# A change to a kernel

A Trainium2 kernel in Tile for eight cores. Each change is traced through the code before it is run; then its result is given, and at the end why.

## The inputs

From the reference program:

~~~python
D_MODEL = 1024
BATCH = 1
SEQ = 1024
DEPTH = 1
N_MEM = 256
DN_HEADS = 4
DN_HEAD_DIM = 128
DN_CONV = 4
DN_CHUNK = 64
SA_HEADS = 4
SA_HEAD_DIM = 64
SA_KV_RANK = 128
IDX_HEADS = 8
IDX_DIM = 64
IDX_TOPK_MAX = 256
QBLOCK = 128
MEM_HEADS = 4
MEM_HEAD_DIM = 64
DN_WIDTH = DN_HEADS * DN_HEAD_DIM
SA_WIDTH = SA_HEADS * SA_HEAD_DIM
MEM_WIDTH = MEM_HEADS * MEM_HEAD_DIM
MIX_WIDTH = DN_WIDTH + SA_WIDTH + MEM_WIDTH
IN_SPLITS = (
    DN_WIDTH, DN_WIDTH, DN_WIDTH, DN_WIDTH, DN_HEADS, DN_HEADS,
    SA_WIDTH, SA_KV_RANK, SA_WIDTH, IDX_HEADS * IDX_DIM, IDX_DIM, IDX_HEADS,
    MEM_WIDTH, MEM_WIDTH,
)
IN_WIDTH = sum(IN_SPLITS)
DEEPNORM_ALPHA = (2.0 * DEPTH) ** 0.25
DEEPNORM_BETA = (8.0 * DEPTH) ** -0.25
LN_EPS = 1e-5
RMS_EPS = 1e-6
kernel_name = 'hybrid_deltanet_dsa_memory_deepnorm'
_drawn_inputs = setup_float32
def setup_float32(seed: int = 0) -> dict:
    key = jax.random.key(0)
    ks = jax.random.split(key, 14)
    nrm = jax.random.normal
    x = nrm(ks[0], (BATCH, SEQ, D_MODEL), jnp.float32)
    mem = nrm(ks[1], (BATCH, N_MEM, D_MODEL), jnp.float32)
    w_in = nrm(ks[2], (DEPTH, D_MODEL, IN_WIDTH), jnp.float32) * D_MODEL ** -0.5
    v0 = 2 * DN_WIDTH
    w_in = w_in.at[:, :, v0:v0 + DN_WIDTH].multiply(DEEPNORM_BETA)
    conv_w = nrm(ks[3], (DEPTH, DN_CONV, 3 * DN_WIDTH), jnp.float32) * DN_CONV ** -0.5
    dn_a_log = jnp.log(jax.random.uniform(ks[4], (DEPTH, DN_HEADS), jnp.float32, 1.0, 16.0))
    dt = jnp.exp(jax.random.uniform(ks[5], (DEPTH, DN_HEADS), jnp.float32,
                                    float(np.log(1e-3)), float(np.log(1e-1))))
    dn_dt_bias = dt + jnp.log(-jnp.expm1(-dt))
    dn_norm_w = 1.0 + 0.02 * nrm(ks[6], (DEPTH, DN_HEAD_DIM), jnp.float32)
    kv_norm_w = 1.0 + 0.02 * nrm(ks[7], (DEPTH, SA_KV_RANK), jnp.float32)
    w_uk = nrm(ks[8], (DEPTH, SA_HEADS, SA_KV_RANK, SA_HEAD_DIM), jnp.float32) * SA_KV_RANK ** -0.5
    w_uv = nrm(ks[9], (DEPTH, SA_HEADS, SA_KV_RANK, SA_HEAD_DIM), jnp.float32) * (SA_KV_RANK ** -0.5 * DEEPNORM_BETA)
    w_mem_kv = nrm(ks[10], (DEPTH, D_MODEL, 2 * MEM_WIDTH), jnp.float32) * D_MODEL ** -0.5
    w_mem_kv = w_mem_kv.at[:, :, MEM_WIDTH:].multiply(DEEPNORM_BETA)
    w_out = nrm(ks[11], (DEPTH, MIX_WIDTH, D_MODEL), jnp.float32) * (MIX_WIDTH ** -0.5 * DEEPNORM_BETA)
    ln_g = 1.0 + 0.02 * nrm(ks[12], (DEPTH, D_MODEL), jnp.float32)
    ln_b = 0.02 * nrm(ks[13], (DEPTH, D_MODEL), jnp.float32)
    return {'x': x, 'mem': mem, 'w_in': w_in, 'conv_w': conv_w, 'dn_a_log': dn_a_log,
            'dn_dt_bias': dn_dt_bias, 'dn_norm_w': dn_norm_w, 'kv_norm_w': kv_norm_w,
            'w_uk': w_uk, 'w_uv': w_uv, 'w_mem_kv': w_mem_kv, 'w_out': w_out,
            'ln_g': ln_g, 'ln_b': ln_b}
def setup_float32(seed=0):
    import zlib
    import numpy as np
    out = dict(_drawn_inputs(seed))
    spreads = {}
    factors = {'mem': 6.608,
     'dn_a_log': 2.915,
     'dn_norm_w': 59.472,
     'kv_norm_w': 26.665,
     'w_uk': 2.796,
     'w_mem_kv': 5.886,
     'ln_g': 8.359,
     'ln_b': 7.939}
    for name, (base, spread) in spreads.items():
        noise = np.random.default_rng([zlib.crc32(name.encode()), seed]).standard_normal(out[name].shape)
        drawn = base * np.exp(spread * noise) if base else spread * noise
        out[name] = __import__('jax').numpy.asarray(drawn.astype(out[name].dtype))
    for name, factor in factors.items():
        out[name] = (out[name] * factor).astype(out[name].dtype)
    return out
def setup_inputs():
    return {k: jnp.asarray(v).astype(jnp.bfloat16) for k, v in setup_float32(0).items()}
~~~

## The kernel

This version passes the check below. Parts that the changes do not touch are left out, as marked.

~~~python
import math
import ml_dtypes
import numpy as np
import concourse.bass as bass
from concourse import mybir
F32 = mybir.dt.float32
BF = mybir.dt.bfloat16
FP16 = mybir.dt.float16
A = mybir.AluOpType
AF = mybir.ActivationFunctionType
AX = mybir.AxisListType
GROUPS = [list(range(8))]
ALPHA = 2.0 ** 0.25
NIT = 12
BIS_LO = 2.0 ** -7
def input_shard_spec():
    return {}
def _consts():
    i = np.arange(128)
    ident = np.eye(128, dtype=np.float32)
    ones = np.ones((128, 128), np.float32)
    masks = []
# ... lines 23 to 27 left out
    cb = np.concatenate([ident, ones] + masks, 1).astype(ml_dtypes.bfloat16)
    maskT = np.where(i[None, :] >= i[:, None], 0.0, -1e30).astype(np.float32)
    cols = np.zeros((128, 16), np.float32)
# ... lines 31 to 51 left out
    pc = np.zeros((8, 128, 4), np.float32)
# ... lines 53 to 56 left out
def kernel(tc, ins, outs):
    nc = tc.nc
    V, S, G, T = nc.vector, nc.scalar, nc.gpsimd, nc.tensor
# ... lines 60 to 62 left out
    d_cb = nc.inline_tensor(cb_h, name="c_cb")
# ... lines 64 to 66 left out
    d_pc = nc.inline_tensor(pc_h, name="c_pc")
    pid = nc.partition_id()
    h = pid // 2
    half = pid % 2
    last = {}
    def mm(tile, out_ap, lhsT, rhs, start=True, stop=True):
        ins_ = T.matmul(out_ap, lhsT=lhsT, rhs=rhs, start=start, stop=stop)
        _chain(tile, ins_)
        return ins_
    def tr(tile, out_ap, in_ap, ident):
        ins_ = T.transpose(out_ap, in_ap, ident)
        _chain(tile, ins_)
        return ins_
    NOSYNC = mybir.DependencyInfo(mybir.DependencyClass.NoSync, mybir.DependencyReason.DATA)
    SYNC = mybir.DependencyInfo(mybir.DependencyClass.Sync, mybir.DependencyReason.DATA)
    def after(a, b, kind=NOSYNC):
        tc.add_manual_dep(a.ins, b.ins.name, kind, reason="order")
    phase = {"pre": None, "members": []}
    def new_phase(name):
        pre = S.preload_act_table_set(name)
        for m in phase["members"]:
            after(pre, m)
        phase["pre"], phase["members"] = pre, []
    def act(out_ap, in_ap, func, **kw):
        ins_ = S.activation(out_ap, in_ap, func, **kw)
        if func in (AF.Exp, AF.Ln, AF.Tanh):
            after(ins_, phase["pre"])
            phase["members"].append(ins_)
        return ins_
    def _chain(tile, ins_):
        prev = last.get(id(tile))
        if prev is not None:
            tc.add_manual_dep(
                ins_.ins, prev[1].ins.name,
                mybir.DependencyInfo(mybir.DependencyClass.NoSync, mybir.DependencyReason.DATA),
                reason="order in bank",
            )
        last[id(tile)] = (tile, ins_)
    with tc.sbuf_pool(name="sb", bufs=1) as sb, tc.psum_pool(name="pp", bufs=1) as pp:
        def st(shape, dt, name):
            return sb.tile(shape, dt, name=name)
        def ps(dt=F32, cols=None):
            cols = cols or (512 if dt == F32 else 1024)
            return pp.tile([128, cols], dt, name="ps", tag="ps", bufs=3)
        def big():
            return pp.tile([128, 1024], F32, name="big", tag="big", bufs=2)
        new_phase("natural_log_exp_and_others")
        cb = st([128, 9 * 128], BF, "cb")
        cf = st([128, 272], F32, "cf")
        xo = st([128, 1024], BF, "xo")
        xh = sb.tile([128, 4, 1024], BF, name="xh", tag="B8a", bufs=1)
        xhalo = st([3, 1024], BF, "xhalo")
        win = w_in[0].rearrange("(kt p) n -> p kt n", p=128)
        wc = st([128, 8, 128], BF, "wc")
        wkw = st([128, 8, 72], BF, "wkw")
        nc.sync.dma_start(xo[0:64, :], x[0, bass.ds(pid * 64, 64), :])
        nc.scalar.dma_start(cb[:, 0:256], d_cb[:, 0:256])
        nc.sync.dma_start(xo[64:128, :], x[0, bass.ds(pid * 64 + 512, 64), :])
        nc.scalar.dma_start(wc[:], win[:, :, 2312:2440])
        nc.sync.dma_start(wkw[:], win[:, :, 3208:3280])
        kvw = st([128, 128], BF, "kvw")
        nc.scalar.dma_start(kvw[:], ins["kv_norm_w"][0:1, :].to_broadcast([128, 128]))
        xhv = x[0, bass.ds(half * 512, 512), :].rearrange("(t p) c -> p t c", p=128)
        nc.sync.dma_start(xh[:, 0:2, :], xhv[:, 0:2, :])
        nc.scalar.dma_start(cf[:], d_cf[:])
        nc.sync.dma_start(xh[:, 2:4, :], xhv[:, 2:4, :])
        nc.scalar.dma_start(xhalo[:], x[0, bass.ds(half * 509, 3), :])
        wbq = st([128, 8, 264], BF, "wbq")
        nc.scalar.dma_start(wbq[:], win[:, :, 2048:2312])
        pc = st([128, 4], F32, "pc")
        nc.scalar.dma_start(pc[:], d_pc[bass.ds(pid, 1), :, :].rearrange("o p c -> p (o c)"))
        cw = st([128, 3, 4], BF, "cw")
        cwv = ins["conv_w"][0].rearrange("j (b c) -> c b j", b=3)
        for b in range(3):
            nc.gpsimd.dma_start(cw[:, b, :], cwv[bass.ds(h * 128, 128), b, :])
        hsc = st([128, 4], BF, "hsc")
        nc.gpsimd.dma_start(hsc[:, 0:1], ins["dn_dt_bias"][0:1, bass.ds(h, 1)].to_broadcast([128, 1]))
        nc.gpsimd.dma_start(hsc[:, 1:2], ins["dn_a_log"][0:1, bass.ds(h, 1)].to_broadcast([128, 1]))
        nc.gpsimd.dma_start(hsc[:, 2:3], ins["dn_norm_w"].rearrange("o d -> d o"))
        wdn = sb.tile([128, 8, 4, 128], BF, name="wdn", tag="B8c", bufs=1)
        def load_wdn(b):
            return nc.sync.dma_start(wdn[:, :, b, :], w_in[0][:, bass.ds(h * 128 + 512 * b, 128)].rearrange("(kt p) n -> p kt n", p=128))
        load_wdn(1)
        load_wdn(0)
        ident = cb[:, 0:128]
        ones = cb[:, 128:256]
        lmask = [cb[:, 256 + 128 * i : 384 + 128 * i] for i in range(7)]
        maskT = cf[:, 0:128]
        identf = cf[:, 128:256]
        col = lambda i: cf[:, 256 + i : 257 + i]
        halfc = pc[:, 0:1]
        ident16 = st([128, 128], FP16, "ident16")
        V.tensor_copy(ident16[:], ident)
        wki = st([128, 8, 2, 64], BF, "wki")
        G.tensor_copy(wki[:], wkw[:, :, 0:64].unsqueeze(2).to_broadcast([128, 8, 2, 64]))
        qiT = st([128, 4, 2, 128], FP16, "qiT")
        G.memset(qiT[:], 0.0)
        wukT = st([128, 4, 128], BF, "wukT")
        G.memset(wukT[:], 0.0)
        xoT = st([128, 8, 128], BF, "xoT")
        p = ps(BF)
        for kt in range(8):
            tr(p, p[:, kt * 128 : kt * 128 + 128], xo[:, kt * 128 : kt * 128 + 128], ident)
        V.tensor_copy(xoT[:].rearrange("p a b -> p (a b)"), p[:])
        pay1 = st([128, 384], FP16, "pay1")
        all1 = st([128, 8, 384], FP16, "all1")
        wcol = st([128, 8], F32, "wcol")
        pc_ = ps()
        for kt in range(8):
            mm(pc_, pc_[:, 0:128], xoT[:, kt, :], wc[:, kt, :], kt == 0, kt == 7)
        for kt in range(8):
            mm(pc_, pc_[:, 128:136], xoT[:, kt, :], wkw[:, kt, 64:72], kt == 0, kt == 7)
        pk = ps()
        for kt in range(8):
            mm(pk, pk[:, 0:128], wki[:, kt, :, :].rearrange("p a b -> p (a b)"), xoT[:, kt, :], kt == 0, kt == 7)
        css = st([128, 4], F32, "css")
        cj = st([128, 128], F32, "cj")
        S.activation(cj[:], pc_[:, 0:128], AF.Square, accum_out=css[:, 0:1])
        act(css[:, 1:2], css[:, 0:1], AF.Ln, scale=1.0 / 128, bias=col(3))
        act(css[:, 2:3], css[:, 1:2], AF.Exp, scale=-0.5)
        V.scalar_tensor_tensor(pay1[:, 128:256], pc_[:, 0:128], css[:, 2:3], kvw[:], op0=A.mult, op1=A.mult)
        V.tensor_copy(wcol[:], pc_[:, 128:136])
        V.tensor_copy(pay1[:, 256:384], pk[:, 0:128])
        pct = ps(FP16)
        tr(pct, pct[:, 0:128], pay1[:, 128:256], ident16[:])
        V.tensor_copy(pay1[:, 0:128], pct[:, 0:128])
        with tc.collective(replica_groups=GROUPS, shared_outs=[all1[:]], sems=1, stream="ag1") as cc:
            inc = cc.remote_dma_broadcast_einops(all1[:], pay1[:], remote_sem=cc.sems[0], repeat="R p f -> S p R f")
            cc.wait_inc(cc.sems[0], 16, acquire=[all1[:]])
        xT = sb.tile([128, 8, 512], BF, name="xT", tag="B8d", bufs=1)
        for t in range(4):
            p = ps(BF)
            for kt in range(8):
                tr(p, p[:, kt * 128 : kt * 128 + 128], xh[:, t, kt * 128 : kt * 128 + 128], ident)
            src = p[:].rearrange("p (a b) -> p a b", a=8)
            if t % 2 == 0:
# ... lines 203 to 205 left out
        xhT = st([128, 8, 4], BF, "xhT")
        p = ps(BF)
        for kt in range(8):
            tr(p, p[:, kt * 4 : kt * 4 + 3], xhalo[:, kt * 128 : kt * 128 + 128], ident[0:3, 0:3])
        V.tensor_copy(xhT[:, :, 0:3], p[:, 0:32].rearrange("p (a b) -> p a b", a=8)[:, :, 0:3])
        wbr = sb.tile([128, 2, 8, 128], BF, name="wbr", tag="B4b", bufs=1)
# ... lines 212 to 214 left out
        for kt in range(8):
            mm(pb, pb[:], wbr[:, 0, kt, :], xT[:, kt, :], kt == 0, kt == 7)
        pa = ps()
        for kt in range(8):
# ... lines 219 to 223 left out
        g0 = sb.tile([128, 512], F32, name="g0", tag="T2", bufs=6)
        g1 = sb.tile([128, 512], F32, name="g1", tag="T2", bufs=6)
        g2 = sb.tile([128, 512], F32, name="g2", tag="T2", bufs=6)
# ... lines 227 to 243 left out
        dif = sb.tile([128, 512], F32, name="dif", tag="B2b", bufs=1)
# ... lines 245 to 247 left out
        E = st([128, 512], BF, "E")
# ... lines 249 to 252 left out
        gl = st([128, 4], F32, "gl")
        act(gl[:], glast, AF.Exp)
        gd0 = st([128, 4], F32, "gd0")
        V.tensor_tensor(gd0[:], glast, gcol[:], op=A.subtract)
        gdec = st([128, 4], F32, "gdec")
        act(gdec[:], gd0[:], AF.Exp)
        late = []
        wqi = sb.tile([128, 8, 512], BF, name="wqi", tag="B8b", bufs=1)
        wzs = st([128, 8, 256], BF, "wzs")
        late.append(nc.scalar.dma_start(wqi[:], win[:, :, 2696:3208]))
        late.append(load_wdn(2))
        late.append(load_wdn(3))
        mem = sb.tile([128, 2, 1024], BF, name="mem", tag="B4b", bufs=1)
        wqz = st([128, 8, 2, 64], BF, "wqz")
# ... lines 267 to 282 left out
        wo = st([128, 6, 1024], BF, "wo")
        late.append(nc.scalar.dma_start(wo[:], ins["w_out"][0, 0:768, :].rearrange("(kt p) n -> p kt n", p=128)))
        for l_ in late:
            after(l_, i_xT, SYNC)
        new_phase("exp_and_others")
        bt = sb.tile([128, 512], F32, name="bt", tag="T2", bufs=6)
        act(bt[:], pb[:], AF.Tanh, scale=0.5)
        beta = st([128, 512], BF, "beta")
        betah = st([128, 512], BF, "betah")
        V.tensor_scalar(beta[:], bt[:], 1.0, 0.5, op0=A.add, op1=A.mult)
        V.tensor_scalar(betah[:], bt[:], 1.0, 0.25, op0=A.add, op1=A.mult)
        cd = st([128, 12, 128], BF, "cd")
        G.tensor_tensor(
            cd[:], ident.unsqueeze(1).to_broadcast([128, 12, 128]),
            cw[:].rearrange("p a b -> p (a b)").unsqueeze(2).to_broadcast([128, 12, 128]), op=A.mult)
        hp = st([128, 3, 516], BF, "hp")
        ph = ps()
# ... lines 300 to 303 left out
        x2 = {}
        for b in (1, 0, 2):
# ... lines 306 to 312 left out
            th = sb.tile([128, 512], F32, name="th", tag="T2", bufs=6)
# ... lines 314 to 317 left out
        for kt in range(8):
            mm(p, p[:], wdn[:, kt, 3, :], xT[:, kt, :], kt == 0, kt == 7)
        th = sb.tile([128, 512], F32, name="th", tag="T2", bufs=6)
        act(th[:], p[:], AF.Tanh, scale=0.5)
        sz = st([128, 512], BF, "sz")
        V.scalar_tensor_tensor(sz[:], th[:], 1.0, p[:], op0=A.add, op1=A.mult)
        pq = ps()
        for kt in range(8):
            mm(pq, pq[:], wqz[:, kt, :, :].rearrange("p a b -> p (a b)"), xT[:, kt, :], kt == 0, kt == 7)
        qm = st([128, 512], FP16, "qm")
        S.activation(qm[:], pq[:], AF.Copy, scale=0.125)
        szm = st([128, 512], BF, "szm")
        th = sb.tile([128, 512], F32, name="th", tag="T2", bufs=6)
        act(th[64:128, :], pq[64:128, :], AF.Tanh, scale=0.5)
        V.scalar_tensor_tensor(szm[64:128, :], th[64:128, :], 1.0, pq[64:128, :], op0=A.add, op1=A.mult)
        szs = st([128, 256], BF, "szs")
        p = ps()
        for kt in range(8):
            mm(p, p[:, 0:256], xoT[:, kt, :], wzs[:, kt, :], kt == 0, kt == 7)
        th = sb.tile([128, 512], F32, name="th", tag="T2", bufs=6)
        act(th[:, 0:256], p[:, 0:256], AF.Tanh, scale=0.5)
        V.scalar_tensor_tensor(szs[:], th[:, 0:256], 1.0, p[:, 0:256], op0=A.add, op1=A.mult)
        new_phase("natural_log_exp_and_others")
        p = ps()
        for blk in range(4):
            for kt in range(8):
                mm(p, p[:, blk * 128 : blk * 128 + 128], wqi[:, kt, blk * 128 : blk * 128 + 128], xoT[:, kt, :], kt == 0, kt == 7)
        pv_ = p[:].rearrange("p (a b) -> p a b", a=4)
        S.copy(qiT[0:64, :, 0, :], pv_[0:64])
        V.tensor_copy(qiT[64:128, :, 1, :], pv_[64:128])
        sc = big()
        for j in range(8):
            dg = sb.tile([128, 128], FP16, name="dg", tag="dg", bufs=3)
            V.tensor_scalar(dg[:], ident16[:], wcol[:, j : j + 1], None, op0=A.mult)
            for c in range(2):
                p = ps()
                mm(p, p[:].rearrange("p (a b) -> p a b", a=4), qiT[:, j // 2, j % 2, :], all1[:, 4 * c : 4 * c + 4, 256:384])
                rl = sb.tile([128, 512], FP16, name="rl", tag="rl", bufs=4)
                if c == 0:
                    S.activation(rl[:], p[:], AF.Relu)
                else:
                    V.tensor_scalar(rl[:], p[:], 0.0, None, op0=A.max)
                T.matmul(sc[:, 512 * c : 512 * c + 512], lhsT=dg[:], rhs=rl[:], start=j == 0, stop=j == 7)
        bis = st([128, 16], F32, "bis")
        Bm, rB = bis[:, 0:1], bis[:, 1:2]
        V.tensor_reduce(Bm, sc[:], axis=AX.X, op=A.max, apply_absolute_value=True)
        V.tensor_scalar(Bm, Bm, 1e-30, None, op0=A.max)
        V.reciprocal(rB, Bm)
        scs = sb.tile([128, 1024], F32, name="scs", tag="B4a", bufs=1)
        V.scalar_tensor_tensor(scs[:], sc[:], rB, cmk[:], op0=A.mult, op1=A.add)
        mid = st([128, NIT + 1], F32, "mid")
        V.tensor_copy(mid[:, 0:1], col(5))
        cnt = st([128, 2 * NIT], F32, "cnt")
        uu = st([128, 3 * NIT], F32, "uu")
        cjk = sb.tile([128, 512], BF, name="cjk", tag="cjk", bufs=1)
        cjs = sb.tile([128, 512], BF, name="cjs", tag="cjs", bufs=1)
        for k in range(NIT):
            m_ = mid[:, k : k + 1]
            c1, c2, u_ = cnt[:, 2 * k : 2 * k + 1], cnt[:, 2 * k + 1 : 2 * k + 2], uu[:, k : k + 1]
            V.tensor_scalar(cjk[:], scs[:, 0:512], m_, 0.0, op0=A.is_ge, op1=A.add, accum_out=c1)
            S.activation(cjs[:], scs[:, 512:1024], AF.Sign, scale=-1.0, bias=m_, accum_out=c2)
            V.scalar_tensor_tensor(u_, c2, -0.5, c1, op0=A.mult, op1=A.add)
            w_ = 2.0 ** -k
            V.tensor_scalar(uu[:, NIT + k : NIT + k + 1], u_, -0.25, w_, op0=A.is_ge, op1=A.mult)
            V.scalar_tensor_tensor(mid[:, k + 1 : k + 2], uu[:, NIT + k : NIT + k + 1], -w_ / 2, m_, op0=A.add, op1=A.add)
        wl = 2.0 ** -NIT
        lo, hi, rr = bis[:, 2:3], bis[:, 3:4], bis[:, 4:5]
        V.tensor_scalar(lo, mid[:, NIT : NIT + 1], -wl, None, op0=A.add)
        V.tensor_scalar(hi, mid[:, NIT : NIT + 1], wl, None, op0=A.add)
        V.tensor_scalar(uu[:, 2 * NIT : 3 * NIT], uu[:, 0:NIT], -0.25, -1e5, op0=A.is_ge, op1=A.mult)
        V.tensor_tensor(uu[:, 2 * NIT : 3 * NIT], uu[:, 2 * NIT : 3 * NIT], uu[:, 0:NIT], op=A.add)
        V.tensor_reduce(rr, uu[:, 2 * NIT : 3 * NIT], axis=AX.X, op=A.max, negate=True)
        cand = sb.tile([128, 1024], F32, name="cand", tag="B4b", bufs=1)
        V.scalar_tensor_tensor(cand[:], scs[:], hi, scs[:], op0=A.is_lt, op1=A.mult)
        top = st([128, 24], F32, "top")
        V.max(top[:, 0:8], cand[:])
        V.scalar_tensor_tensor(top[:, 8:16], cf[:, 264:272], rr, top[:, 0:8], op0=A.is_equal, op1=A.mult, accum_out=top[:, 16:17])
        thr = bis[:, 5:6]
        V.tensor_tensor(thr, lo, top[:, 16:17], op=A.max)
        ngm = sb.tile([128, 1024], BF, name="ngm", tag="B2b", bufs=1)
        V.tensor_scalar(ngm[:], scs[:], thr, -1e30, op0=A.is_lt, op1=A.mult)
        qsT = st([128, 256], FP16, "qsT")
        p = ps()
        for blk in range(2):
            for kt in range(8):
                mm(p, p[:, blk * 128 : blk * 128 + 128], wbq[:, kt, 8 + blk * 128 : 136 + blk * 128], xoT[:, kt, :], kt == 0, kt == 7)
        S.activation(qsT[:], p[:, 0:256], AF.Copy, scale=0.125)
        p = ps(BF)
        for hp2 in range(2):
            tr(p, p[:, hp2 * 128 : hp2 * 128 + 128], wuk[:, 2 * hp2 : 2 * hp2 + 2, :].rearrange("p a b -> p (a b)"), ident)
        for hh in range(4):
# ... lines 409 to 412 left out
        for hh in range(4):
            mm(p, p[:, hh * 128 : hh * 128 + 128], wukT[:, hh, :], qsT[:, (hh // 2) * 128 : (hh // 2) * 128 + 128])
        S.copy(qab[:], p[:])
        memT = sb.tile([128, 8, 256], BF, name="memT", tag="B4c", bufs=1)
# ... lines 417 to 424 left out
        for kt in range(8):
# ... lines 426 to 431 left out
        wom = sb.tile([128, 4, 1024], BF, name="wom", tag="B8a", bufs=1)
        nc.sync.dma_start(wom[64:128, :, :], ins["w_out"][0, 768:1024, :].rearrange("(kt p) n -> p kt n", p=64))
        lngb = sb.tile([128, 2, 1024], BF, name="lngb", tag="B4c", bufs=1)
# ... lines 435 to 438 left out
        for b in (1, 0):
            sq = sb.tile([128, 512], BF, name="sq", tag="sq", bufs=2)
# ... lines 441 to 443 left out
            l = sb.tile([128, 512], F32, name="lnt", tag="T2", bufs=6)
# ... lines 445 to 448 left out
            r = sb.tile([128, 512], BF, name="rn", tag="rn", bufs=2)
# ... lines 450 to 455 left out
        csl = [slice(n * 128, n * 128 + 128) for n in range(4)]
        LT = st([128, 512], BF, "LT")
# ... lines 458 to 461 left out
        X = st([128, 512], BF, "X0")
        XT = st([128, 512], BF, "XT0")
        b4 = lambda ap: ap.unsqueeze(1).to_broadcast([128, 4, 128])
        v4 = lambda t: t[:].rearrange("p (a b) -> p a b", a=4)
        L1 = st([128, 512], BF, "L1")
        V.tensor_tensor(v4(L1), v4(LT), b4(lmask[0]), op=A.mult)
        V.tensor_tensor(v4(XT), b4(ident), v4(L1), op=A.subtract)
        p = ps()
        for n in range(4):
            mm(p, p[:, csl[n]], L1[:, csl[n]], ident)
        V.tensor_tensor(v4(X), b4(ident), v4(p), op=A.subtract)
        for lv in range(1, 7):
            Ls = sb.tile([128, 512], BF, name="Ls", tag="Ls", bufs=3)
            (V if lv < 3 else G).tensor_tensor(v4(Ls), v4(LT), b4(lmask[lv]), op=A.mult)
            p = ps()
            for n in range(4):
                mm(p, p[:, csl[n]], Ls[:, csl[n]], X[:, csl[n]])
            P1 = sb.tile([128, 512], BF, name="P1", tag="P1", bufs=2)
            S.activation(P1[:], p[:], AF.Copy, scale=-1.0)
            pt = ps()
            for n in range(4):
                mm(pt, pt[:, csl[n]], ident, XT[:, csl[n]], True, False)
                mm(pt, pt[:, csl[n]], P1[:, csl[n]], XT[:, csl[n]], False, True)
            XTn = sb.tile([128, 512], BF, name="XT", tag="XT", bufs=3)
            V.tensor_copy(XTn[:], pt[:])
            if lv < 6:
                px = ps()
                for n in range(4):
                    mm(px, px[:, csl[n]], ident, X[:, csl[n]], True, False)
                    mm(px, px[:, csl[n]], XT[:, csl[n]], P1[:, csl[n]], False, True)
                Xn = sb.tile([128, 512], BF, name="X", tag="X", bufs=3)
                S.copy(Xn[:], px[:])
                X = Xn
            XT = XTn
        AT = st([128, 512], BF, "AT")
        p = ps()
        for n in range(4):
            mm(p, p[:, csl[n]], knT[:, csl[n]], qnT[:, csl[n]])
        V.tensor_tensor(AT[:], p[:], E[:], op=A.mult)
        qgT = st([128, 512], BF, "qgT")
# ... lines 502 to 520 left out
        U = st([128, 512], BF, "U")
# ... lines 522 to 530 left out
        NT = st([128, 512], BF, "NT")
# ... lines 532 to 542 left out
        cur_f = st([128, 256], F32, "sf0")
        V.memset(cur_b[:, 0:128], 0.0)
        V.memset(cur_f[:, 0:128], 0.0)
        V.tensor_copy(cur_b[:, 128:256], ident)
        V.tensor_copy(cur_f[:, 128:256], ident)
        states = [cur_b]
        for n in range(4):
            w_ = 256 if n < 3 else 128
            p = pp.tile([128, 256], F32, name="ch", tag="ch", bufs=1)
            mm(p, p[:, 0:w_], NT[:, csl[n]], cur_b[:, 0:w_], True, False)
            mm(p, p[:, 0:128], kd[:, csl[n]], U[:, csl[n]], False, True)
            nb = st([128, 256], BF, "sp%d" % (n + 1))
            V.scalar_tensor_tensor(nb[:, 0:w_], cur_f[:, 0:w_], gl[:, n : n + 1], p[:, 0:w_], op0=A.mult, op1=A.add)
            if n < 3:
                nf = st([128, 256], F32, "sf%d" % (n + 1))
                V.scalar_tensor_tensor(nf[:], cur_f[:], gl[:, n : n + 1], p[:], op0=A.mult, op1=A.add)
                cur_f = nf
            cur_b = nb
            states.append(nb)
        all2 = st([128, 8, 128], BF, "all2")
        with tc.collective(replica_groups=GROUPS, shared_outs=[all2[:]], sems=1, stream="ag2") as cc:
            cc.remote_dma_broadcast_einops(all2[:], states[4][:, 0:128], remote_sem=cc.sems[0], repeat="R p f -> S p R f")
            cc.wait_inc(cc.sems[0], 16, acquire=[all2[:]])
        Gm = st([128, 512], BF, "Gm")
        p = ps()
# ... lines 568 to 574 left out
        olf = sb.tile([128, 512], F32, name="olf", tag="T2", bufs=6)
# ... lines 576 to 580 left out
        of = sb.tile([128, 512], F32, name="of", tag="T2", bufs=6)
        V.tensor_tensor(of[:], pg[:], olf[:], op=A.add)
        pay2 = st([128, 8, 64], BF, "pay2")
        all3 = st([128, 8, 64], BF, "all3")
# ... lines 585 to 588 left out
        ol = sb.tile([128, 512], F32, name="ol", tag="T2", bufs=6)
        act(ol[:], pss[:], AF.Ln, scale=1.0 / 128, bias=col(3))
        orr = sb.tile([128, 512], F32, name="orr", tag="T2", bufs=6)
# ... lines 592 to 597 left out
        with tc.collective(replica_groups=GROUPS, shared_outs=[all3[:]], sems=1, stream="a2a") as cc:
            cc.remote_dma_broadcast_einops(all3[:], pay2[:], remote_sem=cc.sems[0], rearrange="R p S f -> S p R f")
            cc.wait_inc(cc.sems[0], 16, acquire=[all3[:]])
        pay3 = st([128, 8, 64], BF, "pay3")
        all4 = st([128, 8, 64], BF, "all4")
# ... lines 603 to 623 left out
        with tc.collective(replica_groups=GROUPS, shared_outs=[all4[64:128]], sems=1, stream="a2m") as cc:
            cc.remote_dma_broadcast_einops(all4[64:128], pay3[64:128], remote_sem=cc.sems[0], rearrange="R p S f -> S p R f")
            cc.wait_inc(cc.sems[0], 16, acquire=[all4[64:128]])
        ast = st([128, 12], F32, "ast")
        plat = ps()
        PQ = sb.tile([128, 4, 1024], FP16, name="PQ", tag="B8d", bufs=1)
        lat = st([128, 512], FP16, "lat")
        for hh in range(4):
# ... lines 632 to 642 left out
            for r in range(8):
                tr(p, p[:, r * 128 : r * 128 + 128], Pq[:, r * 128 : r * 128 + 128], ident16[:])
            PT = sb.tile([128, 1024], FP16, name="PT", tag="PT", bufs=2)
            S.copy(PT[:, 0:512], p[:, 0:512])
            V.tensor_copy(PT[:, 512:1024], p[:, 512:1024])
            for r in range(8):
                mm(plat, plat[:, hs_], all1[:, r, 128:256], PT[:, r * 128 : r * 128 + 128], r == 0, r == 7)
        S.activation(lat[:], plat[:], AF.Copy, scale=1.0 / 64)
        V.reciprocal(ast[:, 8:12], ast[:, 4:8])
        ztn = sb.tile([128, 256], F32, name="ztn", tag="T2", bufs=6)
        V.tensor_tensor(ztn[:].rearrange("p (a b) -> p a b", a=4), szs[:].rearrange("p (a b) -> p a b", a=4), ast[:, 8:12].unsqueeze(2).to_broadcast([128, 4, 64]), op=A.mult)
        osq_ = st([128, 256], BF, "osq_")
        p = ps()
        for hh in range(4):
            mm(p, p[:, hh * 64 : hh * 64 + 64], lat[:, hh * 128 : hh * 128 + 128], wuv[:, hh, :])
        V.scalar_tensor_tensor(osq_[:], p[:, 0:256], 32.0, ztn[:], op0=A.mult, op1=A.mult)
        osT = st([128, 256], BF, "osT")
        p = ps(BF)
        for e in range(2):
            tr(p, p[:, e * 128 : e * 128 + 128], osq_[:, e * 128 : e * 128 + 128], ident)
        S.copy(osT[:], p[:, 0:256])
        py = big()
        for c in range(2):
            cs = slice(512 * c, 512 * c + 512)
            ops = []
            for hh in range(4):
                ops.append((all3[:, 2 * hh : 2 * hh + 2, :].rearrange("p a b -> p (a b)"), wo[:, hh, cs]))
                ops.append((all4[64:128, 2 * hh : 2 * hh + 2, :].rearrange("p a b -> p (a b)"), wom[64:128, hh, cs]))
            for hp2 in range(2):
                ops.append((osT[:, hp2 * 128 : hp2 * 128 + 128], wo[:, 4 + hp2, cs]))
            for i_, (l_, r_) in enumerate(ops):
                mm(py, py[:, cs], l_, r_, i_ == 0, i_ == len(ops) - 1)
        z = sb.tile([128, 1024], F32, name="z", tag="B4a", bufs=1)
        lnc = st([128, 8], F32, "lnc")
        V.scalar_tensor_tensor(z[:], xo[:], ALPHA, py[:], op0=A.mult, op1=A.add, accum_out=lnc[:, 0:1])
        V.tensor_scalar(lnc[:, 1:2], lnc[:, 0:1], -1.0 / 1024, None, op0=A.mult)
        zj = sb.tile([128, 1024], BF, name="zj", tag="B2b", bufs=1)
        S.activation(zj[:], z[:], AF.Square, bias=lnc[:, 1:2], accum_out=lnc[:, 2:3])
        act(lnc[:, 3:4], lnc[:, 2:3], AF.Ln, scale=1.0 / 1024, bias=col(4))
        act(lnc[:, 4:5], lnc[:, 3:4], AF.Exp, scale=-0.5)
        z1 = sb.tile([128, 1024], F32, name="z1", tag="B4b", bufs=1)
# ... lines 684 to 687 left out
        for c in range(2):
            cs = slice(512 * c, 512 * c + 512)
            allo = sb.tile([128, 8, 512], BF, name="allo", tag="B8b" if c == 0 else "B8c", bufs=1)
            with tc.collective(replica_groups=GROUPS, shared_outs=[allo[:]], sems=1, stream="out%d" % c) as cc:
                cc.remote_dma_broadcast_einops(allo[:], zo[:, cs], remote_sem=cc.sems[0], repeat="R p f -> S p R f")
                cc.wait_inc(cc.sems[0], 16, acquire=[allo[:]])
            nc.sync.dma_start(ov[0][:, :, cs], allo[0:64, :, :])
            nc.scalar.dma_start(ov[1][:, :, cs], allo[64:128, :, :])
~~~

## The check

Each version is built for the chip and then run in the instruction-level simulator with its race detector on. The run must end, and the outputs must be finite and agree with the reference within bounds. A version can fail by a data race, a semaphore race, a deadlock, NaN or inf, wrong values, a read of memory that it has not written, or a refusal by the build. The simulator fills memory that was never written with NaN and refuses most reads of bytes that still belong to an earlier tile. Tile gives a tile its slot at its first write; tiles of one tag take their slots in the order in which the code first writes them, while other ready work may be reordered; a deadlock over slots is found when the kernel is built.

## Change 1, to the kernel above

~~~diff
--- before.py
+++ after.py
@@ -89,7 +89,7 @@
         phase["pre"], phase["members"] = pre, []
     def act(out_ap, in_ap, func, **kw):
         ins_ = S.activation(out_ap, in_ap, func, **kw)
-        if func in (AF.Exp, AF.Ln, AF.Tanh):
+        if func in (AF.Ln, AF.Tanh):
             after(ins_, phase["pre"])
             phase["members"].append(ins_)
         return ins_
@@ -107,7 +107,7 @@
             return sb.tile(shape, dt, name=name)
         def ps(dt=F32, cols=None):
             cols = cols or (512 if dt == F32 else 1024)
-            return pp.tile([128, cols], dt, name="ps", tag="ps", bufs=3)
+            return pp.tile([128, cols], dt, name="ps", tag="ps", bufs=4)
         def big():
             return pp.tile([128, 1024], F32, name="big", tag="big", bufs=2)
         new_phase("natural_log_exp_and_others")
@@ -119,22 +119,18 @@
         win = w_in[0].rearrange("(kt p) n -> p kt n", p=128)
         wc = st([128, 8, 128], BF, "wc")
         wkw = st([128, 8, 72], BF, "wkw")
+        nc.scalar.dma_start(cb[:, 0:256], d_cb[:, 0:256])
+        nc.scalar.dma_start(wkw[:], win[:, :, 3208:3280])
         nc.sync.dma_start(xo[0:64, :], x[0, bass.ds(pid * 64, 64), :])
-        nc.scalar.dma_start(cb[:, 0:256], d_cb[:, 0:256])
         nc.sync.dma_start(xo[64:128, :], x[0, bass.ds(pid * 64 + 512, 64), :])
-        nc.scalar.dma_start(wc[:], win[:, :, 2312:2440])
-        nc.sync.dma_start(wkw[:], win[:, :, 3208:3280])
+        wqi = sb.tile([128, 8, 512], BF, name="wqi", tag="B8b", bufs=1)
+        i_wqi = nc.scalar.dma_start(wqi[:], win[:, :, 2696:3208])
+        nc.sync.dma_start(wc[:], win[:, :, 2312:2440])
         kvw = st([128, 128], BF, "kvw")
         nc.scalar.dma_start(kvw[:], ins["kv_norm_w"][0:1, :].to_broadcast([128, 128]))
-        xhv = x[0, bass.ds(half * 512, 512), :].rearrange("(t p) c -> p t c", p=128)
-        nc.sync.dma_start(xh[:, 0:2, :], xhv[:, 0:2, :])
+        pc = st([128, 4], F32, "pc")
         nc.scalar.dma_start(cf[:], d_cf[:])
-        nc.sync.dma_start(xh[:, 2:4, :], xhv[:, 2:4, :])
-        nc.scalar.dma_start(xhalo[:], x[0, bass.ds(half * 509, 3), :])
-        wbq = st([128, 8, 264], BF, "wbq")
-        nc.scalar.dma_start(wbq[:], win[:, :, 2048:2312])
-        pc = st([128, 4], F32, "pc")
-        nc.scalar.dma_start(pc[:], d_pc[bass.ds(pid, 1), :, :].rearrange("o p c -> p (o c)"))
+        nc.gpsimd.dma_start(pc[:], d_pc[bass.ds(pid, 1), :, :].rearrange("o p c -> p (o c)"))
         cw = st([128, 3, 4], BF, "cw")
         cwv = ins["conv_w"][0].rearrange("j (b c) -> c b j", b=3)
         for b in range(3):
@@ -146,8 +142,6 @@
         wdn = sb.tile([128, 8, 4, 128], BF, name="wdn", tag="B8c", bufs=1)
         def load_wdn(b):
             return nc.sync.dma_start(wdn[:, :, b, :], w_in[0][:, bass.ds(h * 128 + 512 * b, 128)].rearrange("(kt p) n -> p kt n", p=128))
-        load_wdn(1)
-        load_wdn(0)
         ident = cb[:, 0:128]
         ones = cb[:, 128:256]
         lmask = [cb[:, 256 + 128 * i : 384 + 128 * i] for i in range(7)]
@@ -167,31 +161,54 @@
         p = ps(BF)
         for kt in range(8):
             tr(p, p[:, kt * 128 : kt * 128 + 128], xo[:, kt * 128 : kt * 128 + 128], ident)
-        V.tensor_copy(xoT[:].rearrange("p a b -> p (a b)"), p[:])
-        pay1 = st([128, 384], FP16, "pay1")
-        all1 = st([128, 8, 384], FP16, "all1")
+        xoTf = xoT[:].rearrange("p a b -> p (a b)")
+        V.tensor_copy(xoTf[:, 0:512], p[:, 0:512])
+        S.copy(xoTf[:, 512:1024], p[:, 512:1024])
+        payk = st([128, 128], FP16, "payk")
+        allk = st([128, 8, 128], FP16, "allk")
+        pk = ps()
+        for kt in range(8):
+            mm(pk, pk[:, 0:128], wki[:, kt, :, :].rearrange("p a b -> p (a b)"), xoT[:, kt, :], kt == 0, kt == 7)
+        i_payk = V.tensor_copy(payk[:], pk[:, 0:128])
+        with tc.collective(replica_groups=GROUPS, shared_outs=[allk[:]], sems=1, stream="ag1") as cc:
+            cc.remote_dma_broadcast_einops(allk[:], payk[:], remote_sem=cc.sems[0], repeat="R p f -> S p R f")
+            cc.wait_inc(cc.sems[0], 16, acquire=[allk[:]])
+        pay1 = st([128, 256], FP16, "pay1")
+        all1 = st([128, 8, 256], FP16, "all1")
         wcol = st([128, 8], F32, "wcol")
         pc_ = ps()
         for kt in range(8):
             mm(pc_, pc_[:, 0:128], xoT[:, kt, :], wc[:, kt, :], kt == 0, kt == 7)
         for kt in range(8):
             mm(pc_, pc_[:, 128:136], xoT[:, kt, :], wkw[:, kt, 64:72], kt == 0, kt == 7)
-        pk = ps()
-        for kt in range(8):
-            mm(pk, pk[:, 0:128], wki[:, kt, :, :].rearrange("p a b -> p (a b)"), xoT[:, kt, :], kt == 0, kt == 7)
         css = st([128, 4], F32, "css")
         cj = st([128, 128], F32, "cj")
         S.activation(cj[:], pc_[:, 0:128], AF.Square, accum_out=css[:, 0:1])
         act(css[:, 1:2], css[:, 0:1], AF.Ln, scale=1.0 / 128, bias=col(3))
         act(css[:, 2:3], css[:, 1:2], AF.Exp, scale=-0.5)
+        V.tensor_copy(wcol[:], pc_[:, 128:136])
         V.scalar_tensor_tensor(pay1[:, 128:256], pc_[:, 0:128], css[:, 2:3], kvw[:], op0=A.mult, op1=A.mult)
-        V.tensor_copy(wcol[:], pc_[:, 128:136])
-        V.tensor_copy(pay1[:, 256:384], pk[:, 0:128])
         pct = ps(FP16)
         tr(pct, pct[:, 0:128], pay1[:, 128:256], ident16[:])
         V.tensor_copy(pay1[:, 0:128], pct[:, 0:128])
-        with tc.collective(replica_groups=GROUPS, shared_outs=[all1[:]], sems=1, stream="ag1") as cc:
-            inc = cc.remote_dma_broadcast_einops(all1[:], pay1[:], remote_sem=cc.sems[0], repeat="R p f -> S p R f")
+        p = ps()
+        for blk in range(4):
+            for kt in range(8):
+                mm(p, p[:, blk * 128 : blk * 128 + 128], wqi[:, kt, blk * 128 : blk * 128 + 128], xoT[:, kt, :], kt == 0, kt == 7)
+        pv_ = p[:].rearrange("p (a b) -> p a b", a=4)
+        S.copy(qiT[0:64, :, 0, :], pv_[0:64])
+        V.tensor_copy(qiT[64:128, :, 1, :], pv_[64:128])
+        xhv = x[0, bass.ds(half * 512, 512), :].rearrange("(t p) c -> p t c", p=128)
+        second_loads = []
+        second_loads.append(nc.sync.dma_start(xh[:, 0:2, :], xhv[:, 0:2, :]))
+        second_loads.append(nc.sync.dma_start(xh[:, 2:4, :], xhv[:, 2:4, :]))
+        second_loads.append(nc.scalar.dma_start(xhalo[:], x[0, bass.ds(half * 509, 3), :]))
+        wbq = st([128, 8, 264], BF, "wbq")
+        second_loads.append(nc.scalar.dma_start(wbq[:], win[:, :, 2048:2312]))
+        for l_ in second_loads:
+            after(l_, i_payk, SYNC)
+        with tc.collective(replica_groups=GROUPS, shared_outs=[all1[:]], sems=1, stream="ag1c") as cc:
+            cc.remote_dma_broadcast_einops(all1[:], pay1[:], remote_sem=cc.sems[0], repeat="R p f -> S p R f")
             cc.wait_inc(cc.sems[0], 16, acquire=[all1[:]])
         xT = sb.tile([128, 8, 512], BF, name="xT", tag="B8d", bufs=1)
         for t in range(4):
@@ -257,9 +274,9 @@
         gdec = st([128, 4], F32, "gdec")
         act(gdec[:], gd0[:], AF.Exp)
         late = []
-        wqi = sb.tile([128, 8, 512], BF, name="wqi", tag="B8b", bufs=1)
         wzs = st([128, 8, 256], BF, "wzs")
-        late.append(nc.scalar.dma_start(wqi[:], win[:, :, 2696:3208]))
+        late.append(load_wdn(1))
+        late.append(load_wdn(0))
         late.append(load_wdn(2))
         late.append(load_wdn(3))
         mem = sb.tile([128, 2, 1024], BF, name="mem", tag="B4b", bufs=1)
@@ -291,67 +308,13 @@
         betah = st([128, 512], BF, "betah")
         V.tensor_scalar(beta[:], bt[:], 1.0, 0.5, op0=A.add, op1=A.mult)
         V.tensor_scalar(betah[:], bt[:], 1.0, 0.25, op0=A.add, op1=A.mult)
-        cd = st([128, 12, 128], BF, "cd")
-        G.tensor_tensor(
-            cd[:], ident.unsqueeze(1).to_broadcast([128, 12, 128]),
-            cw[:].rearrange("p a b -> p (a b)").unsqueeze(2).to_broadcast([128, 12, 128]), op=A.mult)
-        hp = st([128, 3, 516], BF, "hp")
-        ph = ps()
-        for b in range(3):
-            for kt in range(8):
-                mm(ph, ph[:, b * 4 : b * 4 + 3], wdn[:, kt, b, :], xhT[:, kt, 0:3], kt == 0, kt == 7)
-        V.tensor_scalar(hp[:, :, 0:3], ph[:, 0:12].rearrange("p (a b) -> p a b", a=3)[:, :, 0:3], halfc, None, op0=A.mult)
-        x2 = {}
-        for b in (1, 0, 2):
-            p = ps()
-            for kt in range(8):
-                mm(p, p[:], wdn[:, kt, b, :], xT[:, kt, :], kt == 0, kt == 7)
-            S.copy(hp[:, b, 3:515], p[:])
-            py = ps()
-            for j in range(4):
-                mm(py, py[:], cd[:, b * 4 + j, :], hp[:, b, j : j + 512], j == 0, j == 3)
-            th = sb.tile([128, 512], F32, name="th", tag="T2", bufs=6)
-            act(th[:], py[:], AF.Tanh, scale=0.5)
-            x2[b] = st([128, 512], BF, "x2%d" % b)
-            V.scalar_tensor_tensor(x2[b][:], th[:], 1.0, py[:], op0=A.add, op1=A.mult)
-        p = ps()
-        for kt in range(8):
-            mm(p, p[:], wdn[:, kt, 3, :], xT[:, kt, :], kt == 0, kt == 7)
-        th = sb.tile([128, 512], F32, name="th", tag="T2", bufs=6)
-        act(th[:], p[:], AF.Tanh, scale=0.5)
-        sz = st([128, 512], BF, "sz")
-        V.scalar_tensor_tensor(sz[:], th[:], 1.0, p[:], op0=A.add, op1=A.mult)
-        pq = ps()
-        for kt in range(8):
-            mm(pq, pq[:], wqz[:, kt, :, :].rearrange("p a b -> p (a b)"), xT[:, kt, :], kt == 0, kt == 7)
-        qm = st([128, 512], FP16, "qm")
-        S.activation(qm[:], pq[:], AF.Copy, scale=0.125)
-        szm = st([128, 512], BF, "szm")
-        th = sb.tile([128, 512], F32, name="th", tag="T2", bufs=6)
-        act(th[64:128, :], pq[64:128, :], AF.Tanh, scale=0.5)
-        V.scalar_tensor_tensor(szm[64:128, :], th[64:128, :], 1.0, pq[64:128, :], op0=A.add, op1=A.mult)
-        szs = st([128, 256], BF, "szs")
-        p = ps()
-        for kt in range(8):
-            mm(p, p[:, 0:256], xoT[:, kt, :], wzs[:, kt, :], kt == 0, kt == 7)
-        th = sb.tile([128, 512], F32, name="th", tag="T2", bufs=6)
-        act(th[:, 0:256], p[:, 0:256], AF.Tanh, scale=0.5)
-        V.scalar_tensor_tensor(szs[:], th[:, 0:256], 1.0, p[:, 0:256], op0=A.add, op1=A.mult)
-        new_phase("natural_log_exp_and_others")
-        p = ps()
-        for blk in range(4):
-            for kt in range(8):
-                mm(p, p[:, blk * 128 : blk * 128 + 128], wqi[:, kt, blk * 128 : blk * 128 + 128], xoT[:, kt, :], kt == 0, kt == 7)
-        pv_ = p[:].rearrange("p (a b) -> p a b", a=4)
-        S.copy(qiT[0:64, :, 0, :], pv_[0:64])
-        V.tensor_copy(qiT[64:128, :, 1, :], pv_[64:128])
         sc = big()
         for j in range(8):
             dg = sb.tile([128, 128], FP16, name="dg", tag="dg", bufs=3)
             V.tensor_scalar(dg[:], ident16[:], wcol[:, j : j + 1], None, op0=A.mult)
             for c in range(2):
                 p = ps()
-                mm(p, p[:].rearrange("p (a b) -> p a b", a=4), qiT[:, j // 2, j % 2, :], all1[:, 4 * c : 4 * c + 4, 256:384])
+                mm(p, p[:].rearrange("p (a b) -> p a b", a=4), qiT[:, j // 2, j % 2, :], allk[:, 4 * c : 4 * c + 4, :])
                 rl = sb.tile([128, 512], FP16, name="rl", tag="rl", bufs=4)
                 if c == 0:
                     S.activation(rl[:], p[:], AF.Relu)
@@ -396,6 +359,53 @@
         V.tensor_tensor(thr, lo, top[:, 16:17], op=A.max)
         ngm = sb.tile([128, 1024], BF, name="ngm", tag="B2b", bufs=1)
         V.tensor_scalar(ngm[:], scs[:], thr, -1e30, op0=A.is_lt, op1=A.mult)
+        cd = st([128, 12, 128], BF, "cd")
+        G.tensor_tensor(
+            cd[:], ident.unsqueeze(1).to_broadcast([128, 12, 128]),
+            cw[:].rearrange("p a b -> p (a b)").unsqueeze(2).to_broadcast([128, 12, 128]), op=A.mult)
+        hp = st([128, 3, 516], BF, "hp")
+        ph = ps()
+        for b in range(3):
+            for kt in range(8):
+                mm(ph, ph[:, b * 4 : b * 4 + 3], wdn[:, kt, b, :], xhT[:, kt, 0:3], kt == 0, kt == 7)
+        V.tensor_scalar(hp[:, :, 0:3], ph[:, 0:12].rearrange("p (a b) -> p a b", a=3)[:, :, 0:3], halfc, None, op0=A.mult)
+        x2 = {}
+        for b in (1, 0, 2):
+            p = ps()
+            for kt in range(8):
+                mm(p, p[:], wdn[:, kt, b, :], xT[:, kt, :], kt == 0, kt == 7)
+            S.copy(hp[:, b, 3:515], p[:])
+            py = ps()
+            for j in range(4):
+                mm(py, py[:], cd[:, b * 4 + j, :], hp[:, b, j : j + 512], j == 0, j == 3)
+            th = sb.tile([128, 512], F32, name="th", tag="T2", bufs=6)
+            act(th[:], py[:], AF.Tanh, scale=0.5)
+            x2[b] = st([128, 512], BF, "x2%d" % b)
+            V.scalar_tensor_tensor(x2[b][:], th[:], 1.0, py[:], op0=A.add, op1=A.mult)
+        p = ps()
+        for kt in range(8):
+            mm(p, p[:], wdn[:, kt, 3, :], xT[:, kt, :], kt == 0, kt == 7)
+        th = sb.tile([128, 512], F32, name="th", tag="T2", bufs=6)
+        act(th[:], p[:], AF.Tanh, scale=0.5)
+        sz = st([128, 512], BF, "sz")
+        V.scalar_tensor_tensor(sz[:], th[:], 1.0, p[:], op0=A.add, op1=A.mult)
+        pq = ps()
+        for kt in range(8):
+            mm(pq, pq[:], wqz[:, kt, :, :].rearrange("p a b -> p (a b)"), xT[:, kt, :], kt == 0, kt == 7)
+        qm = st([128, 512], FP16, "qm")
+        S.activation(qm[:], pq[:], AF.Copy, scale=0.125)
+        szm = st([128, 512], BF, "szm")
+        th = sb.tile([128, 512], F32, name="th", tag="T2", bufs=6)
+        act(th[64:128, :], pq[64:128, :], AF.Tanh, scale=0.5)
+        V.scalar_tensor_tensor(szm[64:128, :], th[64:128, :], 1.0, pq[64:128, :], op0=A.add, op1=A.mult)
+        szs = st([128, 256], BF, "szs")
+        p = ps()
+        for kt in range(8):
+            mm(p, p[:, 0:256], xoT[:, kt, :], wzs[:, kt, :], kt == 0, kt == 7)
+        th = sb.tile([128, 512], F32, name="th", tag="T2", bufs=6)
+        act(th[:, 0:256], p[:, 0:256], AF.Tanh, scale=0.5)
+        V.scalar_tensor_tensor(szs[:], th[:, 0:256], 1.0, p[:, 0:256], op0=A.add, op1=A.mult)
+        new_phase("natural_log_exp_and_others")
         qsT = st([128, 256], FP16, "qsT")
         p = ps()
         for blk in range(2):
@@ -470,29 +480,35 @@
         for n in range(4):
             mm(p, p[:, csl[n]], L1[:, csl[n]], ident)
         V.tensor_tensor(v4(X), b4(ident), v4(p), op=A.subtract)
+        XT_full, X_full = XT, X
+        XTg = [XT_full[:, g * 256 : g * 256 + 256] for g in range(2)]
+        Xg = [X_full[:, g * 256 : g * 256 + 256] for g in range(2)]
+        XTend = st([128, 512], BF, "XTend")
+        c2 = [slice(0, 128), slice(128, 256)]
         for lv in range(1, 7):
             Ls = sb.tile([128, 512], BF, name="Ls", tag="Ls", bufs=3)
-            (V if lv < 3 else G).tensor_tensor(v4(Ls), v4(LT), b4(lmask[lv]), op=A.mult)
-            p = ps()
-            for n in range(4):
-                mm(p, p[:, csl[n]], Ls[:, csl[n]], X[:, csl[n]])
-            P1 = sb.tile([128, 512], BF, name="P1", tag="P1", bufs=2)
-            S.activation(P1[:], p[:], AF.Copy, scale=-1.0)
-            pt = ps()
-            for n in range(4):
-                mm(pt, pt[:, csl[n]], ident, XT[:, csl[n]], True, False)
-                mm(pt, pt[:, csl[n]], P1[:, csl[n]], XT[:, csl[n]], False, True)
-            XTn = sb.tile([128, 512], BF, name="XT", tag="XT", bufs=3)
-            V.tensor_copy(XTn[:], pt[:])
-            if lv < 6:
-                px = ps()
-                for n in range(4):
-                    mm(px, px[:, csl[n]], ident, X[:, csl[n]], True, False)
-                    mm(px, px[:, csl[n]], XT[:, csl[n]], P1[:, csl[n]], False, True)
-                Xn = sb.tile([128, 512], BF, name="X", tag="X", bufs=3)
-                S.copy(Xn[:], px[:])
-                X = Xn
-            XT = XTn
+            G.tensor_tensor(v4(Ls), v4(LT), b4(lmask[lv]), op=A.mult)
+            for g in range(2):
+                p = ps()
+                for n in range(2):
+                    mm(p, p[:, c2[n]], Ls[:, csl[2 * g + n]], Xg[g][:, c2[n]])
+                P1 = sb.tile([128, 256], BF, name="P1", tag="P1%d" % g, bufs=2)
+                S.activation(P1[:], p[:, 0:256], AF.Copy, scale=-1.0)
+                p = ps()
+                for n in range(2):
+                    mm(p, p[:, c2[n]], P1[:, c2[n]], XTg[g][:, c2[n]])
+                if lv < 6:
+                    for n in range(2):
+                        mm(p, p[:, 256 + n * 128 : 384 + n * 128], ident, Xg[g][:, c2[n]], True, False)
+                        mm(p, p[:, 256 + n * 128 : 384 + n * 128], XTg[g][:, c2[n]], P1[:, c2[n]], False, True)
+                    Xn = sb.tile([128, 256], BF, name="X", tag="X%d" % g, bufs=2)
+                    S.copy(Xn[:], p[:, 256:512])
+                    XTn = sb.tile([128, 256], BF, name="XT", tag="XT%d" % g, bufs=2)
+                    V.tensor_tensor(XTn[:], p[:, 0:256], XTg[g], op=A.add)
+                    Xg[g], XTg[g] = Xn[:], XTn[:]
+                else:
+                    V.tensor_tensor(XTend[:, g * 256 : g * 256 + 256], p[:, 0:256], XTg[g], op=A.add)
+        XT = XTend
         AT = st([128, 512], BF, "AT")
         p = ps()
         for n in range(4):
@@ -548,7 +564,7 @@
         states = [cur_b]
         for n in range(4):
             w_ = 256 if n < 3 else 128
-            p = pp.tile([128, 256], F32, name="ch", tag="ch", bufs=1)
+            p = ps()
             mm(p, p[:, 0:w_], NT[:, csl[n]], cur_b[:, 0:w_], True, False)
             mm(p, p[:, 0:128], kd[:, csl[n]], U[:, csl[n]], False, True)
             nb = st([128, 256], BF, "sp%d" % (n + 1))
@@ -647,6 +663,13 @@
             V.tensor_copy(PT[:, 512:1024], p[:, 512:1024])
             for r in range(8):
                 mm(plat, plat[:, hs_], all1[:, r, 128:256], PT[:, r * 128 : r * 128 + 128], r == 0, r == 7)
+        py = big()
+        for c in range(2):
+            cs = slice(512 * c, 512 * c + 512)
+            for hh in range(4):
+                mm(py, py[:, cs], all4[64:128, 2 * hh : 2 * hh + 2, :].rearrange("p a b -> p (a b)"), wom[64:128, hh, cs], hh == 0, False)
+            for hh in range(4):
+                mm(py, py[:, cs], all3[:, 2 * hh : 2 * hh + 2, :].rearrange("p a b -> p (a b)"), wo[:, hh, cs], False, False)
         S.activation(lat[:], plat[:], AF.Copy, scale=1.0 / 64)
         V.reciprocal(ast[:, 8:12], ast[:, 4:8])
         ztn = sb.tile([128, 256], F32, name="ztn", tag="T2", bufs=6)
@@ -661,17 +684,10 @@
         for e in range(2):
             tr(p, p[:, e * 128 : e * 128 + 128], osq_[:, e * 128 : e * 128 + 128], ident)
         S.copy(osT[:], p[:, 0:256])
-        py = big()
         for c in range(2):
             cs = slice(512 * c, 512 * c + 512)
-            ops = []
-            for hh in range(4):
-                ops.append((all3[:, 2 * hh : 2 * hh + 2, :].rearrange("p a b -> p (a b)"), wo[:, hh, cs]))
-                ops.append((all4[64:128, 2 * hh : 2 * hh + 2, :].rearrange("p a b -> p (a b)"), wom[64:128, hh, cs]))
             for hp2 in range(2):
-                ops.append((osT[:, hp2 * 128 : hp2 * 128 + 128], wo[:, 4 + hp2, cs]))
-            for i_, (l_, r_) in enumerate(ops):
-                mm(py, py[:, cs], l_, r_, i_ == 0, i_ == len(ops) - 1)
+                mm(py, py[:, cs], osT[:, hp2 * 128 : hp2 * 128 + 128], wo[:, 4 + hp2, cs], False, hp2 == 1)
         z = sb.tile([128, 1024], F32, name="z", tag="B4a", bufs=1)
         lnc = st([128, 8], F32, "lnc")
         V.scalar_tensor_tensor(z[:], xo[:], ALPHA, py[:], op0=A.mult, op1=A.add, accum_out=lnc[:, 0:1])
~~~

### Trace

1. Hunks in order.
 - `act`: Exp leaves the phase bookkeeping.
 - `ps`: bufs 3 to 4.
 - Input loads: reordered over the queues. `wqi` (B8b) loads early; `pc` moves to gpsimd.
 - `load_wdn(1)` and `load_wdn(0)` move to `late`.
 - Front: xoT is evacuated by two engines. New `payk`/`allk` with stream "ag1". `pay1` and `all1` shrink to 256 columns, stream "ag1c". The qiT projection moves up. `xh`, `xhalo`, `wbq` loads wait on `i_payk`.
 - Index scores, bisection and `ngm` now precede the conv and gate block; scores read `allk`.
 - Triangular inverse: split into two groups of 256 columns, with tags P1g, Xg, XTg and the tile `XTend`.
 - State chain: the [128, 256] tile of tag "ch" becomes `ps()`.
 - Output projection: all4 and all3 terms are issued before the osT terms.

2. Table sets. Could an Exp run under a set that lacks it? The sets used are `natural_log_exp_and_others` and `exp_and_others`. The Trainium skill (ScalarE: Activation LUTs) puts exp in both. Ln and Tanh remain members, so each stays inside its phase. Exp needs no bracket.

3. PSUM banks. Before: ps 3 + big 2 × 2 + ch 1 = 8. After: ps 4 + big 4 = 8. Full but legal.

4. Early loads. `wki` reads `wkw`, written by the scalar-queue DMA. `xoT` reads `xo` and `cb[:, 0:256]`, both loaded. `wc` is loaded before `pc_`. `qiT` is zeroed by `G.memset` and then filled in halves; `wqi` is loaded before its projection. `cf` supplies `col(3)`. Each read has its writer above it.
 The two halves of xoT leave one bank through V and S. Tile serialises two engines within one bank of a tensor, so there is no collision.

5. Payload indices. `pay1[:, 128:256]` is the normalised c and `pay1[:, 0:128]` its transpose, so both halves are written before the send. The printed reader `all1[:, r, 128:256]` fits 256 columns. The scores read `allk[:, 4 * c : 4 * c + 4, :]`, which is 4 × 128 = 512 columns and matches p. `allk` has 8 rows; c=1 reads rows 4..7. Lines 632 to 642 also may read `all1` and are not printed. The former name `inc` is gone; no printed line reads it.

6. Moved conv block and slots. Question: can `cand` (B4b) wait for ever on `mem`? `cand` needs the readers of `mem` finished. Those are in left-out lines, presumably near memT, after the conv block. The conv block's ps tiles (`ph`, three p/py pairs, the z tile, `pq`, the szs tile) are consumed by S copies, Tanh and V operations. None reads `cand`, `thr` or `ngm`. Other ready work may pass the waiting `cand`, so these lines show no cycle.
 `pb` stays live until the `bt` Tanh, which still precedes the scores. The T2 order is unchanged: bt, then th six times.

7. Deferred loads. `after(l_, i_payk, SYNC)` names an instruction issued earlier than the loads. `wdn` blocks 1 and 0 are in `late`, behind `i_xT`; `i_xT` depends on xh and not on wdn. No loop forms.

8. Inverse, lv=1, g=0. p[:, 0:128] = Ls0ᵀX0 and p[:, 128:256] = Ls1ᵀX1; P1 is their negation, 256 wide. Next p: columns 0:256 get P1ᵀXT with start and stop both true.
 Then n=0 starts at 256:384 with ident, and accumulates XTᵀP1 there; n=1 does so at 384:512. Each start clears the bits of the whole bank. Does that spoil a sum? Columns 0:256 are complete already, and 256:384 is complete before n=1 starts; only bits are cleared, not data. `_chain` keeps this order.
 XTn = P1ᵀXT + XT, the same algebra as the ident matmul. The shapes are 256 against 256.
 lv=3: with bufs=2, Xn takes the slot of the X from lv=1, whose last readers were lv=2 matmuls. Free by then.
 lv=6: no Xn; `XTend[:, g * 256 : g * 256 + 256]` is written for g=0 and 1, so all 512 columns are filled. G on Ls touches SBUF only, and V takes one PSUM input. Sound.

9. SBUF. Out: P1 2048 + XT 3072 + X 3072 = 8192 bytes. In: 2048 + 2048 + 2048 + XTend 1024 = 7168. payk + allk = 256 + 2048, balanced by pay1 and all1 losing 256 + 2048. The net is 1024 bytes smaller.

10. State chain, n=0. `p = ps()` uses dt=F32 and cols None, so `cols = 512`: p is [128, 512].
 The two matmuls write p[:, 0:256] and p[:, 0:128]. `nb[:, 0:w_]` uses p[:, 0:w_] with w_ = 256: equal widths.
 Next, the unchanged line: `V.scalar_tensor_tensor(nf[:], cur_f[:], gl[:, n : n + 1], p[:], op0=A.mult, op1=A.add)`. nf is [128, 256] and cur_f is [128, 256], but p[:] is now [128, 512]. With the old `pp.tile([128, 256], ...)` all three had 256.
 Does any line narrow p? The hunk changes only the allocation line, and the nf line lies just outside its context. `v4(p)` elsewhere splits such a tile into 4 × 128, which confirms 512. So the second tensor input has twice the elements of the first input and the output. n=1 and n=2 repeat it; n=3 skips the branch.
 No legal elementwise instruction has these shapes. The mismatch is present while the instruction is being built. Were it let through, columns 256:512 would hold an earlier tile's bytes. The Trainium skill does not say what the builder checks here.

11. Output projection. For c=0 the all4 term hh=0 starts the bank, the all3 terms and then osT follow without start, and `hp2 == 1` stops it. c=1 lies in the other bank of `py`. The osT phase writes its own ps tiles, not `py`, and the chain keeps the order. The sum holds the same ten terms as before.

12. Weighing. The front, reordering, inverse and projection close on printed lines. One fault remains, certain on every schedule: 256 + 256 against 512 elements in the `nf` operation, met as the kernel is traced, before any scheduling or simulation. The forecast is a build refusal on operand shapes; the lesser alternative is a stale read if the shapes are not compared.

Verdict before the run: the build refuses it (chance of passing: 4 in 100).

### Result

The version was refused by the build.

~~~text
AssertionError: In a pool, same tags must have the same bufs, align_bytes and offset, but bufs 2 != 1 or align_bytes 32 != 32 or offset None != None for X0
~~~

## Trying a fix

The message says that tag X0 was asked for with 2 buffers and with 1; alignment 32 and offset None agree. `X = st([128, 512], BF, "X0")` passes only a name, so its tag is X0 with the pool's `bufs=1`. The change's inverse builds `tag="X%d" % g` with `bufs=2`: at lv=1, g=0 that is X0 again, and the build stops. `tag="XT%d" % g` would meet `st([128, 512], BF, "XT0")` next. The before version used plain X and XT. The repair needs tags that no named tile has; renaming the two rings keeps the two groups and both buffers. Making the starting tiles bufs=2 would merge 512-column tiles into the rings. Step 10's separate fault lies behind this one: `nf` has 256 columns and `p[:]` 512, so that operand is narrowed too.

~~~diff
--- before.py
+++ after.py
@@ -502,7 +502,7 @@
                         mm(p, p[:, 256 + n * 128 : 384 + n * 128], ident, Xg[g][:, c2[n]], True, False)
                         mm(p, p[:, 256 + n * 128 : 384 + n * 128], XTg[g][:, c2[n]], P1[:, c2[n]], False, True)
-                    Xn = sb.tile([128, 256], BF, name="X", tag="X%d" % g, bufs=2)
+                    Xn = sb.tile([128, 256], BF, name="X", tag="Xg%d" % g, bufs=2)
                     S.copy(Xn[:], p[:, 256:512])
-                    XTn = sb.tile([128, 256], BF, name="XT", tag="XT%d" % g, bufs=2)
+                    XTn = sb.tile([128, 256], BF, name="XT", tag="XTg%d" % g, bufs=2)
                     V.tensor_tensor(XTn[:], p[:, 0:256], XTg[g], op=A.add)
                     Xg[g], XTg[g] = Xn[:], XTn[:]
@@ -572,5 +572,5 @@
             if n < 3:
                 nf = st([128, 256], F32, "sf%d" % (n + 1))
-                V.scalar_tensor_tensor(nf[:], cur_f[:], gl[:, n : n + 1], p[:], op0=A.mult, op1=A.add)
+                V.scalar_tensor_tensor(nf[:], cur_f[:], gl[:, n : n + 1], p[:, 0:256], op0=A.mult, op1=A.add)
                 cur_f = nf
             cur_b = nb
~~~

Tags Xg0, Xg1, XTg0 and XTg1 match no printed name, so each ring has one setting. The rings take 4 × 2 × 512 = 4096 bytes per partition, as step 9 counted. The `nf` operands are all 256 columns wide, and for n < 3 the first matmul writes all of them. PSUM stays at eight banks. The remaining risk is a slot cycle around the moved blocks, or something in left-out lines, which the tag check would have hidden. Chance of passing: 80 in 100.

The patched version passed the check.

The run confirms that the patched version as a whole passes the check; it was not run on a chip. The patch cures the fault for the check: starting tiles and rings no longer share a tag. It gives up nothing of the change, neither the two groups nor their two buffers, and adds no order. The `XT0` rename and the narrowed `nf` operand were not tested alone, so neither is proven needed by a run.

## Why change 1 failed

Within a pool, every use of one tag must have the same bufs, align_bytes and offset: the rule comes from the message, which also shows that a tile given only a name takes that name as its tag. Before the change the rings used the tags `"X"` and `"XT"`, which differ from the names of the starting tiles. The `nf` line did not cause this refusal. Its output and `cur_f` have 256 columns, and the old [128, 256] tile of tag "ch" made the whole-tile read `p[:]` fit them; what the build does with the 512-column `p[:]` is not shown.

On a chip. The build refuses this version, so no program exists and nothing reaches a chip.

The trace in hindsight. The verdict, a build refusal, was right, but for a wrong cause. Step 10 decided it, on `p[:]` being 512 columns against 256 in the `nf` line. That mismatch is in the code, and the patched version has `p[:, 0:256]`. It lies after the inverse, so the build never reached it, and no run shows its own outcome.

Step 8 is false in "Sound": at g=0 its tags expand to names that the starting tiles already hold with bufs 1. Step 12 is false in "One fault remains" and in counting the inverse among what closes: two tag clashes stand there, and both come before the `nf` line. Its forecast of a refusal on operand shapes is false too: the message names the tag X0. It is also false that the reordering closes on printed lines, since step 6 rests on lines left out. Step 6 guessed where `mem` is read, in left-out lines. The patched version passes with that order and with the 8 banks of step 3, which settles both for the check.

To carry over. When a change builds tags from a format string, expand every value and compare the results with all tags of that pool, including names given to tiles without a tag; a match must have the same bufs, align_bytes and offset, and it shares those slots. When a tile's allocation is replaced by a wider one, check every full-tile read such as `p[:]`.
